# A change to a kernel

A Trainium2 kernel in raw Bass. Each change is traced through the code before it is run; then its result is given, and at the end why.

## The inputs

From the reference program:

~~~python
D_MODEL = 1024
BATCH = 1
SEQ = 512
DEPTH = 1
D_MIX = D_MODEL
HEAD_DIM = 64
ATTN_WIDTH = D_MIX // 2
CONV_WIDTH = D_MIX - ATTN_WIDTH
N_HEADS = ATTN_WIDTH // HEAD_DIM
N_KV_HEADS = 2
GQA_GROUP = N_HEADS // N_KV_HEADS
KV_WIDTH = N_KV_HEADS * HEAD_DIM
N_CONV_GROUPS = CONV_WIDTH // HEAD_DIM
WINDOW = 128
CONV_K = 3
IN_WIDTH = ATTN_WIDTH + 2 * KV_WIDTH + 3 * CONV_WIDTH
N_KEYS = 128
N_EXPERTS = N_KEYS * N_KEYS
PEER_HEADS = 8
PEER_TOPK = 16
D_KEY = 256
D_HALF = D_KEY // 2
PEER_CHUNK = 128
EPS = 1e-6
NEG = -1e30
GRID_W = 64
F32 = jnp.float32
HY_WIDTH = D_MODEL // 4
NA_HEAD_DIM = 64
NA_WIDTH = D_MODEL // 2
NA_HEADS = NA_WIDTH // NA_HEAD_DIM
POOL_WIDTH = D_MODEL // 4
POOL_WINDOWS = (2, 4, 8, 16)
POOL_GROUPS = len(POOL_WINDOWS)
POOL_GROUP_DIM = POOL_WIDTH // POOL_GROUPS
IN_WIDTH_2 = 3 * HY_WIDTH + 3 * NA_WIDTH + POOL_WIDTH
SHORT_CONV = 3
FILTER_EMB = 33
FILTER_BANDS = (FILTER_EMB - 1) // 2
FILTER_HIDDEN = 64
DECAY_FAST = 0.3
DECAY_SLOW = 1.5
def setup_inputs(seed=0):
    out = dict(first_inputs(seed))
    for name, value in second_inputs(seed + 1).items():
        if name != "x":
            out[name + "_2"] = value
    return out
def setup_inputs(seed=0):
    import zlib
    import numpy as np
    out = dict(_drawn_inputs(seed))
    spreads = {}
    factors = {'attn_sinks': 64.0,
     'attn_out_g': 3.065,
     'conv_out_g': 3.553,
     'norm2_g': 2.739,
     'norm1_g_2': 2.71,
     'hy_short_b_2': 2.717,
     'hy_f_b1_2': 3.338,
     'hy_f_b2_2': 3.04,
     'hy_f_freq_2': 5.482,
     'na_rpb_2': 7.916,
     'mix_norm_g_2': 3.263,
     'norm2_g_2': 4.824,
     'final_g_2': 8.749}
    for name, (base, spread) in spreads.items():
        noise = np.random.default_rng([zlib.crc32(name.encode()), seed]).standard_normal(out[name].shape)
        drawn = base * np.exp(spread * noise) if base else spread * noise
        out[name] = __import__('jax').numpy.asarray(drawn.astype(out[name].dtype))
    for name, factor in factors.items():
        out[name] = (out[name] * factor).astype(out[name].dtype)
    return out
~~~

## The kernel

This version passes the check below. Parts that the changes do not touch are left out, as marked.

~~~python
from contextlib import ExitStack
import concourse.bass as bass
import numpy as np
from concourse import mybir
F32 = mybir.dt.float32
U32 = mybir.dt.uint32
F32R = mybir.dt.float32r
ALU = mybir.AluOpType
ACT = mybir.ActivationFunctionType
AX = mybir.AxisListType
P = 128
T = 512
NT = T // P
D = 1024
# ... lines 15 to 17 left out
BANK = 512
# ... lines 19 to 21 left out
NKEY = 128
PH = 8
PK = 16
NC = 2 * PH
ETILES = NKEY
DENSE = T - P
SPAN = 64
SPANS = DENSE // SPAN
# ... lines 30 to 32 left out
NPAIR = NE // 2
class Steps:
    def __init__(self, eng, sem, base=0):
        self.eng, self.sem, self.base, self.n = eng, sem, base, 0
# ... lines 37 to 40 left out
class Scope(ExitStack):
    def __init__(self, nc, name):
        super().__init__()
        self.nc, self.name, self.sems = nc, name, []
        self.callback(self.free_semaphores)
    def free_semaphores(self):
        for sem in self.sems:
            self.nc.gpsimd.sem_clear(sem)
            self.nc.release_semaphore(sem)
    def sb(self, name, shape, dt=F32):
        return self.enter_context(self.nc.sbuf_tensor(f"{self.name}_{name}", shape, dt))
    def ps(self, name, shape, dt=F32):
        return self.enter_context(self.nc.psum_tensor(f"{self.name}_{name}", shape, dt))
    def sem(self, name):
        self.sems.append(self.nc.alloc_semaphore(f"{self.name}_{name}"))
        return self.sems[-1]
# ... lines 57 to 64 left out
def norm_phase(nc, name, ident, x, g_dram, width=D, groups=1, scale=None, shift=None,
# ... lines 66 to 68 left out
    with Scope(nc, name) as s:
# ... lines 70 to 81 left out
        dve_step, h_ready, turn_done, hi_ready, stored = (s.sem(n) for n in (
# ... lines 83 to 89 left out
        with nc.Block() as block:
            @block.sync
            def _(sp):
                sp.dma_start(g_rows[:], rows(g_dram, P)).then_inc(g_loaded, 16)
                if out_dram is not None:
                    for t in range(NT):
                        sp.wait_ge(h_ready, t + 1)
                        sp.dma_start(out_dram[t * P:(t + 1) * P, :], h[:, t, :]).then_inc(stored, 16)
                    sp.wait_ge(stored, 16 * NT)
# ... lines 99 to 168 left out
def product_phase(nc, name, chunks, width, extra_loads=()):
    RAW, SPLIT, PARTS = 6, 6, 4
    TILES = KD // PARTS
    pieces = [(n, h) for n in range(len(chunks)) for h in range(PARTS)]
    last_of = [PARTS * n + PARTS for n in range(len(chunks))]
    with Scope(nc, name) as s:
        raw = s.sb("raw", [P, RAW, TILES, width])
        split = s.sb("split", [P, SPLIT, 2, TILES, width], F32R)
        banks = s.ps("banks", [P, 8, BANK])
        loaded = [s.sem(f"loaded{i}") for i in range(RAW)]
# ... lines 179 to 186 left out
        with nc.Block() as block:
            @block.sync
            def _(sp):
                for p, (n, h) in enumerate(pieces):
                    if p >= RAW:
                        sp.wait_ge(lo_ready, p - RAW + 1)
                    for to, src in chunks[n][0](raw[:, p % RAW], slice(h * TILES, (h + 1) * TILES)):
                        sp.dma_start(to, src).then_inc(loaded[p % RAW], 16)
# ... lines 195 to 229 left out
            def _(act):
                def split_piece(p):
                    act.wait_ge(loaded[p % RAW], need[p])
# ... lines 233 to 235 left out
                    split_hi(nc.scalar, split[:, p % SPLIT, 0, :, cols], raw[:, p % RAW, :, cols]).then_inc(hi_ready, 1)
# ... lines 237 to 257 left out
def attention_phase(nc, name, ident, units, q_of, k_of, v_of, bias_of, o_of, keys_max, sinks=None,
# ... lines 259 to 261 left out
    with Scope(nc, name) as s:
# ... lines 263 to 277 left out
        with nc.Block() as block:
# ... lines 279 to 281 left out
            def _(pe):
                for i in range(n + 3):
# ... lines 284 to 298 left out
                    if i >= 3:
# ... lines 300 to 303 left out
                        values = v_of(*units[j])
                        for c, v in enumerate(values):
                            last = nc.tensor.matmul(out_ps[:, j % 2, 0:DH], expd_t[:, j % 2, c, :], v,
                                                    start=(c == 0), stop=(c == len(values) - 1))
# ... lines 308 to 416 left out
def ada_phase(nc, A, ada, extra_loads, ones):
    flat = ada[:].rearrange("p i d -> p (i d)")
    w = weight_tiles(A["w_ada"])
    SLOTS = 4
    n_rounds = 6 * D // BANK // SLOTS
    with Scope(nc, "ada") as s:
# ... lines 423 to 427 left out
        loaded = [s.sem(f"loaded{i}") for i in range(SLOTS)]
        c_loaded, b_loaded, extra_loaded, silu_ready, wide_ready, product_done, taken = (s.sem(n) for n in (
            "c_loaded", "b_loaded", "extra_loaded", "silu_ready", "wide_ready", "product_done", "taken"))
        with nc.Block() as block:
            @block.sync
            def _(sp):
                def load(i, j):
                    sp.dma_start(slots[:, j], w[:, :, bass.ds(i * (SLOTS * BANK) + j * BANK, BANK)]).then_inc(loaded[j], 16)
                sp.dma_start(c_col[:], A["c_col"]).then_inc(c_loaded, 16)
                for j in range(SLOTS):
                    load(0, j)
                    if j == 1:
                        sp.dma_start(flat, rows(A["b_ada"], P)).then_inc(b_loaded, 16)
                with sp.Fori(1, n_rounds) as i:
                    for j in range(SLOTS):
                        sp.wait_ge(taken, i * SLOTS + (j + 1 - SLOTS))
                        load(i, j)
# ... lines 445 to 448 left out
            def _(act):
                act.wait_ge(c_loaded, 16)
# ... lines 451 to 454 left out
            def _(pe):
                pe.wait_ge(wide_ready, 1)
                with pe.Fori(0, n_rounds) as i:
                    for j in range(SLOTS):
                        pe.wait_ge(loaded[j], i * 16 + 16)
# ... lines 460 to 464 left out
            def _(dve):
                nc.vector.memset(ones[:], 1.0)
                dve.wait_ge(b_loaded, 16)
                with dve.Fori(0, n_rounds) as i:
                    for j in range(SLOTS):
                        dve.wait_ge(product_done, i * SLOTS + (j + 1))
                        part = flat[:, bass.ds(i * (SLOTS * BANK) + j * BANK, BANK)]
                        nc.vector.tensor_tensor(part, banks[:, j, :], part, ALU.add).then_inc(taken, 1)
def first_projection(nc, A, h_t, feat, values):
# ... lines 474 to 477 left out
    with Scope(nc, "in1b") as s:
# ... lines 479 to 483 left out
        def token(t):
            return (P, P, lambda w_k, part, k: (h_t[:, part, k, t * P:(t + 1) * P], w_k[:, 256:384]), t % 2 == 0,
                    copy_to(values[:, t, :]))
# ... lines 487 to 506 left out
        with nc.Block() as block:
            @block.vector
            def _(dve):
                nc.vector.tensor_tensor(values[:], values[:],
# ... lines 511 to 533 left out
def out_projection(nc, name, w_dram, mix_t, x, bias_dram=None, gate=None):
    w = weight_tiles(w_dram)
    with Scope(nc, name + "b") as s:
        b_rows = s.sb("b_rows", [P, D])
        part = s.sb("part", [P, 2, BANK])
        def output(n, t):
            cols = slice(n * BANK, (n + 1) * BANK)
            def take(eng, bank, step):
                src = bank
                if gate is not None:
                    src = part[:, t % 2, :]
                    step(eng.tensor_tensor(src, bank, b_rows[:, cols], ALU.add))
                    step(eng.tensor_tensor(src, src, gate[:, cols], ALU.mult))
# ... lines 547 to 551 left out
def first_attention(nc, A, ident, feat, values, attn, beside):
    with Scope(nc, "att1c") as s:
# ... lines 554 to 556 left out
        loaded = s.sem("loaded")
        with nc.Block() as block:
            @block.sync
            def _(sp):
                sp.dma_start(mask[:], A["window_mask"]).then_inc(loaded, 16)
                sp.dma_start(sinks[:], rows(A["attn_sinks"], P)).then_inc(loaded, 16)
                sp.wait_ge(loaded, 32)
            @block.vector
            def _(dve):
                dve.wait_ge(loaded, 32)
# ... lines 567 to 570 left out
        attention_phase(
            nc, "att1", ident, units,
            q_of=lambda n, h: feat[part(h), h // 2, n * P:(n + 1) * P],
            k_of=lambda n, h: feat[part(h), 4 + h // 4, max(n - 1, 0) * P:(n + 1) * P],
            v_of=lambda n, h: [values[:, c, 64 * (h // 4):64 * (h // 4) + 64] for c in range(max(n - 1, 0), n + 1)],
# ... lines 576 to 587 left out
def peer_score_phase(nc, A, query_t, score):
    with Scope(nc, "score") as s:
        keys_t = s.sb("keys_t", [P, NC, NKEY])
        score_ps = s.ps("score_ps", [P, 8, 4, NKEY])
        loaded, scored, act_copied, dve_copied = (s.sem(x) for x in ("loaded", "scored", "act_copied", "dve_copied"))
        with nc.Block() as block:
            @block.sync
            def _(sp):
                for half in range(2):
                    sp.dma_start(keys_t[:, half::2, :], A[f"keys_t{half + 1}"]).then_inc(loaded, 16)
            @block.tensor
            def _(pe):
                pe.wait_ge(loaded, 32)
# ... lines 601 to 608 left out
            def copies(eng, copy, parity, copied):
                for g in range(parity, 4 * NT, 2):
                    eng.wait_ge(scored, g + 1)
                    copy(score[:, g // 4, 4 * (g % 4):4 * (g % 4) + 4, :], score_ps[:, g % 8, :, :]).then_inc(copied, 1)
# ... lines 613 to 618 left out
class ExpertDots:
    SLOTS = 2
    def __init__(self, nc, s, A, h_t, dots_dram):
        self.nc, self.A, self.h_t, self.dots_dram = nc, A, h_t, dots_dram
        n = self.SLOTS
        self.raw = s.sb("u_raw", [P, n, KD, P])
        self.split = s.sb("u_split", [P, n, 2, KD, P], F32R)
        self.gelu = s.sb("gelu", [P, n, DENSE])
        self.banks = s.ps("dot_ps", [P, n, BANK])
        self.loaded = [s.sem(f"u_loaded{i}") for i in range(n)]
        self.stored = [s.sem(f"dots_stored{i}") for i in range(n)]
        self.hi_ready, self.lo_ready, self.dotted, self.gelu_ready = (s.sem(x) for x in (
            "u_hi_ready", "u_lo_ready", "dotted", "gelu_ready"))
    def credits(self, eng, name):
        if name == "scalar":
            eng.sem_inc(self.gelu_ready, self.SLOTS)
            for sem in self.stored:
                eng.sem_inc(sem, 16)
        if name == "gpsimd":
            eng.sem_inc(self.lo_ready, self.SLOTS)
        if name == "tensor":
            eng.sem_inc(self.dotted, self.SLOTS)
    def load(self, sp, tile, turn, j):
        sp.wait_ge(self.lo_ready, tile + 1)
        sp.dma_start(self.raw[:, j], self.A["u_tiles"][bass.ds(tile, 1)].rearrange(
            "a p k e -> p (a k) e")).then_inc(self.loaded[j], 16)
    def split_scalar(self, act, tile, turn, j):
        act.wait_ge(self.loaded[j], turn * 16 + 16)
        act.wait_ge(self.dotted, tile + 1)
        split_hi(self.nc.scalar, self.split[:, j, 0], self.raw[:, j]).then_inc(self.hi_ready, 1)
    def split_pool(self, pool, tile, turn, j):
        pool.wait_ge(self.hi_ready, tile + 1)
        split_lo(self.nc.gpsimd, self.split[:, j, 1], self.raw[:, j],
                 self.split[:, j, 0]).then_inc(self.lo_ready, 1)
    def dot(self, pe, tile, turn, j):
        pe.wait_ge(self.lo_ready, tile + 1 + self.SLOTS)
        pe.wait_ge(self.gelu_ready, tile + 1)
        for k in range(KD):
            for i, (u_part, h_part) in enumerate(((0, 0), (0, 1), (1, 0))):
                last = self.nc.tensor.matmul(self.banks[:, j, 0:DENSE], self.split[:, j, u_part, k],
                                             self.h_t[:, h_part, k, T - DENSE:T],
                                             start=(k == 0 and i == 0), stop=(k == KD - 1 and i == 2))
        last.then_inc(self.dotted, 1)
    def activate(self, act, tile, turn, j):
        act.wait_ge(self.dotted, tile + 1 + self.SLOTS)
        act.wait_ge(self.stored[j], turn * 16 + 16)
        self.nc.scalar.activation(self.gelu[:, j], self.banks[:, j, 0:DENSE], ACT.Gelu).then_inc(self.gelu_ready, 1)
# ... lines 666 to 686 stand in the diff
        def turns(eng, body):
            with eng.Fori(0, n_turns // 2) as i:
                for b in range(2):
                    body(i * 2 + b, b, i)
# ... lines 691 to 732 stand in the diff
                    sparse.wait(dve, c)
                    if c >= 1:
                        dve.wait_ge(sparse.used, c)
# ... lines 736 to 754 stand in the diff
                    t, half = o // 2, o % 2
                    cols = slice(half * BANK, (half + 1) * BANK)
                    if o == 2:
                        dve.wait_ge(summed, 2 + n_turns)
                    step(nc.vector.tensor_tensor(part[:, o % 2, :], banks[:, o, :], gate[:, cols], ALU.mult))
                    nc.vector.tensor_tensor(x[:, t, cols], part[:, o % 2, :], x[:, t, cols], ALU.add)
# ... lines 761 to 768 stand in the diff
                                for half in range(2):
                                    last = nc.tensor.matmul(
                                        banks[:, 2 * (t + 1) + half, :], coef_split[:, b, c_part, a, t * P:(t + 1) * P],
                                        v[:, b, v_part, a, half * BANK:(half + 1) * BANK],
                                        start=(first and a == 0 and c_part == 0 and v_part == 0),
                                        stop=(final and a == 1 and c_part == 1), skip_group_check=True)
                    last.then_inc(summed, 1)
                pe.sem_inc(summed, 2)
                multiply(0, 0, first=True)
                multiply(1, 1)
                with pe.Fori(1, n_turns // 2 - 1) as i:
                    for b in range(2):
                        multiply(i * 2 + b, b)
                multiply(n_turns - 2, 0)
                multiply(n_turns - 1, 1, final=True)
HY, NA, PW = 256, 512, 256
FH = 64
# ... lines 786 to 792 left out
def second_projection(nc, A, h_t, feat, values):
# ... lines 794 to 797 left out
    def token(t):
        return (P, NA, lambda w_k, part, k: (h_t[:, part, k, t * P:(t + 1) * P], w_k[:, :]), t % 2 == 0,
                copy_to(values[:, t, :]))
    def cols(at, width):
        return lambda slot, tiles: [(slot[:, :, 0:width], w[:, tiles, at:at + width])]
    chunks, at, f = [], 0, 0
    for width in (512, 256, 512, 512):
        chunks.append((cols(at, width), [feature(P * j, f + j) for j in range(width // P)], slice(0, width)))
        at, f = at + width, f + width // P
    chunks.append((cols(at, NA), [token(t) for t in range(NT)], slice(0, NA)))
    chunks.append((cols(at + NA, PW), [feature(P * j, f + j) for j in range(PW // P)], slice(0, PW)))
    product_phase(nc, "in2", chunks, BANK)
def filter_phase(nc, A, even, odd, feat, pool_y):
    PAD = 8
    W = T + 2 * PAD
    with Scope(nc, "pool") as p, Scope(nc, "filt") as s:
# ... lines 814 to 828 left out
        turns = s.sb("turns", [FH, T])
# ... lines 830 to 834 left out
        loaded, hid_done, arg_ready, sine_ready, taps_done, dve_step = (s.sem(x) for x in (
            "loaded", "hid_done", "arg_ready", "sine_ready", "taps_done", "dve_step"))
        with nc.Block() as block:
            @block.sync
            def _(sp):
                for to, src in ((pos_t[:], A["pos_t"]), (w1[:], A["hy_f_w1_2"][0]), (w2[:], A["hy_f_w2_2"][0]),
# ... lines 841 to 845 left out
                    sp.dma_start(to, src).then_inc(loaded, 16)
# ... lines 847 to 868 left out
            def _(pe):
                pe.wait_ge(loaded, 16 * 8)
# ... lines 871 to 888 left out
            def _(dve):
                step = Steps(dve, dve_step)
                dve.wait_ge(loaded, 16 * 8)
                for i in range(2):
# ... lines 893 to 895 left out
                    step(nc.vector.tensor_scalar(turns[:], arg[:], 1.0 / TWO_PI, ROUND, ALU.mult, ALU.add))
                    step(nc.vector.tensor_scalar(turns[:], turns[:], ROUND, None, ALU.subtract))
                    for part in (PI_1, PI_2, PI_3):
                        step(nc.vector.scalar_tensor_tensor(out=arg[:], in0=turns[:], scalar=-part, in1=arg[:],
# ... lines 900 to 910 left out
def hyena_phase(nc, A, ident, feat, even, odd, hy_y):
    with Scope(nc, "hyen") as s:
# ... lines 913 to 927 left out
        part = s.sb("part", [P, NT, HY])
# ... lines 929 to 932 left out
        with nc.Block() as block:
# ... lines 934 to 941 left out
            def _(pe):
                pe.wait_ge(z_ready, 1)
                for c in range(2):
                    for t in range(NT):
                        last = nc.tensor.transpose(banks[:, c, t * P:(t + 1) * P], z[:, c, t * P:(t + 1) * P], ident[:])
# ... lines 947 to 1010 left out
def bias_table_phase(nc, A, table):
    DR, DC, GW = 15, 31, 64
    with Scope(nc, "bias") as s:
# ... lines 1014 to 1016 left out
        one, loaded, product_done, act_taken, dve_taken = (s.sem(x) for x in (
            "one", "loaded", "product_done", "act_taken", "dve_taken"))
        n = GW // 4
        with nc.Block() as block:
            @block.sync
            def _(sp):
                sp.dma_start(pick[:], A["bias_pick"]).then_inc(loaded, 16)
                sp.wait_ge(one, 1)
                sp.dma_start(bias[0:DC, :], A["rpb_t"]).then_inc(loaded, 16)
            @block.tensor
            def _(pe):
                pe.wait_ge(loaded, 32)
# ... lines 1029 to 1051 left out
def second_attention(nc, A, ident, feat, values, table, attn):
# ... lines 1053 to 1055 left out
    attention_phase(
        nc, "att2", ident, units,
        q_of=lambda t, h: feat[part(h), 6 + h // 2, t * P:(t + 1) * P],
        k_of=lambda t, h: feat[part(h), 10 + h // 2, :],
        v_of=lambda t, h: [values[:, c, DH * h:DH * h + DH] for c in range(NT)],
        bias_of=lambda t, h: table[:, h, (7 - 2 * t) * 64:(7 - 2 * t) * 64 + T],
        o_of=lambda t, h: attn[:, t, DH * h:DH * h + DH], keys_max=T)
class ExpertPieces:
    FIRST, MORE = 6, 6
    UNITS = 24
    SIZE = FF
    def __init__(self, nc, s, A):
        self.A = A
        self.slots = [s.sb(f"raw_first{i}", [P, self.SIZE]) for i in range(self.FIRST)]
        self.loaded = [s.sem(f"piece_loaded{i}") for i in range(self.FIRST + self.MORE)]
    def more(self, s):
        self.slots += [s.sb(f"raw_more{i}", [P, self.SIZE]) for i in range(self.MORE)]
    def load(self, sp, i, u, e):
        if u < 16:
            m, k = ("gate", "up")[u // 8], u % 8
            src = self.A[f"w_{m}_2"][0, 2 * i + e, k * P:(k + 1) * P, :]
        else:
            src = self.A["w_down_2"][0, 2 * i + e].rearrange("(p j) n -> p j n", p=P)[
                :, 2 * (u - 16):2 * (u - 16) + 2, :].rearrange("p j n -> p (j n)")
        slot = (2 * u + e) % (self.FIRST + self.MORE)
        sp.dma_start(self.slots[slot][:], src).then_inc(self.loaded[slot], 16)
def router_phase(nc, A, ident, h_t, h_dram, gate_dram, token_dram, xs_t, token_f, gate, pieces):
    with Scope(nc, "rout") as s:
# ... lines 1084 to 1096 left out
        xs = s.sb("xs", [P, NPAIR, D])
# ... lines 1098 to 1104 left out
        gathered = [s.sem(f"gathered{i}") for i in range(NPAIR)]
        with nc.Block() as block:
            @block.sync
            def _(sp):
                sp.dma_start(w[:], weight_tiles(A["w_router_2"][0])).then_inc(w_loaded, 16)
                for c in range(pieces.FIRST):
                    pieces.load(sp, 0, c // 2, c % 2)
# ... lines 1112 to 1115 left out
                sp.dma_start(gate[:], gate_dram.rearrange("(i e) s -> (e s) i", e=2),
# ... lines 1117 to 1121 left out
            def _(pe):
# ... lines 1123 to 1131 left out
                for t in range(NT):
                    last = nc.tensor.transpose(aff_ps[:, t * P:(t + 1) * P], aff[:, t, :], ident[:])
                last.then_inc(turned, 1)
                for g in range(2 * NPAIR):
                    i, half = g // 2, g % 2
                    pe.wait_ge(gathered[i], 16)
                    if g >= 4:
                        pe.wait_ge(xs_taken, g - 3)
                    for j in range(4):
                        c = 4 * half + j
                        last = nc.tensor.transpose(turn_ps[:, g % 4, j, :], xs[:, i, c * P:(c + 1) * P], ident[:])
# ... lines 1143 to 1154 left out
            def _(pool):
                pool.wait_ge(token_ready, 1)
                for i in range(NPAIR):
                    nc.gpsimd.indirect_dma_start(
                        out=xs[:, i, :], out_offset=None, in_=h_dram,
                        in_offset=bass.IndirectOffsetOnAxis(ap=token_u[:, i:i + 1], axis=0)).then_inc(gathered[i], 16)
# ... lines 1161 to 1185 left out
def moe_phase(nc, A, ident, xs_t, token_f, gate, x, pieces):
    KF = FF // P
    UNITS = pieces.UNITS
    RAW = pieces.FIRST + pieces.MORE
    assert (2 * UNITS) % RAW == 0
    with Scope(nc, "moe") as s:
# ... lines 1192 to 1195 left out
        y = s.sb("y", [P, D])
# ... lines 1197 to 1212 left out
        with nc.Block() as block:
            @block.sync
            def _(sp):
                sp.dma_start(iota[:], rows(A["iota512"], P)).then_inc(iota_loaded, 16)
                for i in range(NPAIR):
                    for u in range(UNITS):
                        n = i * UNITS + u
                        for e in range(2):
# ... lines 1221 to 1224 left out
                            pieces.load(sp, i, u, e)
            @block.tensor
            def _(pe):
# ... lines 1228 to 1237 left out
                def turn(i, n):
# ... lines 1239 to 1241 left out
                    for j in range(4):
                        last = nc.tensor.transpose(turn_ps[:, n % 2, j, :], hid_rows[:, :, 4 * n + j], ident[:])
                    last.then_inc(turned, 1)
                for i in range(NPAIR):
                    for u in range(UNITS):
                        q = i * UNITS + u
                        for e in range(2):
                            slot = (2 * q + e) % RAW
                            pe.wait_ge(pieces.loaded[slot], 16 * ((2 * q + e) // RAW + 1))
# ... lines 1251 to 1264 left out
                        else:
                            if u == 16:
                                for n in range(2):
                                    turn(i, n)
# ... lines 1269 to 1272 left out
                            for k in range(2):
                                j = (u - 16) * 2 + k
                                for half in range(2):
                                    for e in range(2):
                                        last = nc.tensor.matmul(
                                            y_ps[of(e), half, :], hid_t[:, j, of(e)],
                                            w[e][:, k * D + half * BANK:k * D + (half + 1) * BANK],
# ... lines 1280 to 1283 left out
                        if u in (16, 17):
                            turn(i, u - 14)
# ... lines 1286 to 1311 left out
            def _(dve):
                def build_spread(i):
                    if i >= 1:
                        dve.wait_ge(spread_done, i * 8)
                    nc.vector.tensor_scalar(spread[:], iota[:], token_f[:, i:i + 1], gate[:, i:i + 1],
# ... lines 1317 to 1339 left out
class Order:
    def __init__(self, eng, sem):
        self.eng, self.sem, self.n = eng, sem, 0
# ... lines 1343 to 1349 left out
class SparseTokens:
    NR = 4
    def __init__(self, nc, s, rows_dram, expert, name, gathered):
        self.nc, self.rows_dram, self.expert, self.gathered = nc, rows_dram, expert, gathered
        self.rows = s.sb(f"{name}_rows", [P, self.NR, D])
        self.used = s.sem(f"{name}_used")
    def gather(self, pool, c):
        b = c % self.NR
        if c >= self.NR:
            pool.wait_ge(self.used, c - self.NR + 1)
        self.nc.gpsimd.indirect_dma_start(
            out=self.rows[:, b, :], out_offset=None, in_=self.rows_dram,
# ... lines 1362 to 1368 stand in the diff
    PER_SPAN = SPAN // SET
    PARTS = 8
    PART = NKEY // PARTS
    at = NT * NC * NKEY
    with Scope(nc, "peer") as s:
        cand = shared[:, at:at + PH * PK * PK].rearrange("p (h i j) -> p h i j", h=PH, i=PK)
        at += PH * PK * PK
        hot = shared[:, at:at + PH * PK * PK].rearrange("p (s i) -> p s i", i=PK)
        at += PH * PK * PK
        shifted = shared[:, at:at + NT * PH * PK].rearrange("p (t h k) -> p t h k", t=NT, h=PH)
        at += NT * PH * PK
        expd = shared[:, at:at + NT * PH * PK].rearrange("p (n k) -> p n k", k=PK)
        stage = shared[:].rearrange("p (b e t) -> p b e t", b=2, e=NKEY)
# ... lines 1382 to 1391 left out
        choice_t = s.sb("choice_t", [P, 3, DENSE])
# ... lines 1393 to 1397 left out
        sparse = SparseTokens(nc, s, A["peer_u"], expert, "u", gathered)
# ... lines 1399 to 1401 left out
         hot2_ready, gated, product_done, staged, h_ready, slot_gelu_ready) = (s.sem(x) for x in (
             "iota_loaded", "order", "shift_ready", "exp_ready", "expert_ready", "choice_ready", "turned",
             "choice_turned", "hot1_ready", "hot2_ready", "gated", "product_done", "staged", "h_ready",
             "slot_gelu_ready"))
        stored = [s.sem(f"stored{b}") for b in range(2)]
        LEFT = ETILES - FIRST
        after_tile = [LAG + 4 * n // 3 for n in range(SETS)]
# ... lines 1409 to 1415 stand in the diff
                sp.dma_start(iota[:], rows(A["iota"], P)).then_inc(iota_loaded, 16)
                with sp.Fori(0, CHOICE) as i:
                    for j in range(2):
                        dots.load(sp, i * 2 + j, i, j)
                def store_part(span, part):
                    if part == 0:
                        sp.wait_ge(staged, PER_SPAN * (span + 1))
                    sp.dma_start(weight_dram[span, :, part * PART:(part + 1) * PART, :],
                                 stage[:, span % 2, part * PART:(part + 1) * PART, :]).then_inc(stored[span % 2], 16)
                part = 0
                for r in range(LEFT):
                    dots.load(sp, FIRST + r, (FIRST + r) // 2, r % 2)
                    while part < PARTS * SPANS and r >= after_tile[PER_SPAN * (part // PARTS + 1) - 1] + 4 + part % PARTS:
                        store_part(part // PARTS, part % PARTS)
                        part += 1
# ... lines 1431 to 1436 stand in the diff
            @block.gpsimd
            def _(pool):
                dots.credits(pool, "gpsimd")
                with pool.Fori(0, CHOICE - 1) as i:
                    for j in range(2):
                        dots.split_pool(pool, i * 2 + j, i, j)
                for r in range(-2, LEFT):
                    dots.split_pool(pool, FIRST + r, (FIRST + r) // 2, r % 2)
                    if r == -1:
                        pool.wait_ge(expert_ready, 1)
                        for c in range(sparse.NR):
                            sparse.gather(pool, c)
                    for c in slots_of(r):
                        if c >= sparse.NR:
                            sparse.gather(pool, c)
            @block.tensor
            def _(pe):
                dots.credits(pe, "tensor")
                with pe.Fori(0, CHOICE) as i:
                    for j in range(2):
                        dots.dot(pe, i * 2 + j, i, j)
                for r in range(LEFT):
                    dots.dot(pe, FIRST + r, (FIRST + r) // 2, r % 2)
                    if r == 1:
                        pe.wait_ge(choice_ready, 1)
                        for i in range(3):
                            for t in range(1, NT):
                                last = nc.tensor.transpose(banks[:, i, (t - 1) * P:t * P], choice[:, i, t, :], ident[:])
# ... lines 1465 to 1476 left out
            def _(act):
                dots.credits(act, "scalar")
                nc.scalar.preload_act_table(ACT.Gelu)
                dots.split_scalar(act, 0, 0, 0)
                dots.split_scalar(act, 1, 0, 1)
                with act.Fori(0, CHOICE - 1) as i:
                    for j in range(2):
                        dots.split_scalar(act, i * 2 + (j + 2), i + 1, j)
                        dots.activate(act, i * 2 + j, i, j)
# ... lines 1486 to 1491 left out
                def stage_set(n):
                    span, to = n // PER_SPAN, (n % PER_SPAN) * SET
                    act.wait_ge(product_done, n + 1)
                    if span >= 2 and to == 0:
                        act.wait_ge(stored[span % 2], 16 * PARTS * (span // 2))
# ... lines 1497 to 1500 left out
                for r in range(-2, LEFT):
                    if r + 2 < LEFT:
                        dots.split_scalar(act, FIRST + r + 2, (FIRST + r) // 2 + 1, r % 2)
                    dots.activate(act, FIRST + r, (FIRST + r) // 2, r % 2)
# ... lines 1505 to 1512 left out
                act.wait_ge(sparse.used, P)
                nc.scalar.activation(slot_gelu[:], slot_dot[:], ACT.Gelu).then_inc(slot_gelu_ready, 1)
            @block.vector
            def _(dve):
# ... lines 1517 to 1519 left out
                nc.vector.tensor_copy(h_ps[:].rearrange("p a n -> p (a n)"), h_row[:]).then_inc(h_ready, 1)
# ... lines 1521 to 1537 left out
                for t in range(NT):
                    for c in range(0, NC, 2):
                        best16([(val[:, c + a, :], idx[:, c + a, :], score[:, t, c + a, :]) for a in range(2)])
# ... lines 1541 to 1549 left out
                    for i, (op, by) in enumerate(((ALU.logical_shift_right, 4), (ALU.bitwise_and, 15))):
# ... lines 1551 to 1558 left out
                        step(nc.vector.tensor_reduce(choice[:, i, t, :], hot, AX.X, ALU.add))
# ... lines 1560 to 1563 left out
                    if t == 0:
                        step(nc.vector.scalar_tensor_tensor(out=expert_f[:], in0=choice[:, 0, 0, :], scalar=float(NKEY),
                                                            in1=choice[:, 1, 0, :], op0=ALU.mult, op1=ALU.add))
                        nc.vector.tensor_copy(expert[:], expert_f[:]).then_inc(expert_ready, 1)
# ... lines 1568 to 1571 left out
                nc.vector.tensor_tensor(
                    choice[:, 2].rearrange("p t (h k) -> p (t h) k", h=PH), expd,
                    total_inv[:].unsqueeze(2).to_broadcast([P, NT * PH, PK]), ALU.mult).then_inc(choice_ready, 1)
                for i in range(3):
                    dve.wait_ge(turned, i + 1)
                    nc.vector.tensor_copy(choice_t[:, i, :], banks[:, i, 0:DENSE]).then_inc(choice_turned, 1)
# ... lines 1578 to 1583 left out
                for r in range(LEFT):
# ... lines 1585 to 1588 left out
                        hot_of(hot1, 0, n).then_inc(hot1_ready, 1)
                        hot_of(hot2, 1, n).then_inc(hot2_ready, 1)
                    for c in slots_of(r):
                        slot(nc, dve, sparse, c, h_ps, slot_dot)
                dve.wait_ge(slot_gelu_ready, 1)
                nc.vector.tensor_tensor(slot_coef[:], slot_gelu[:], choice[:, 2, 0, :], ALU.mult)
def slot(nc, dve, sparse, c, h_ps, slot_dot):
    sparse.wait(dve, c)
# ... lines 1597 to 1602 stand in the diff
        if name in taps:
            with Scope(nc, "tap" + name) as s:
                done = s.sem("done")
                with nc.Block() as block:
                    @block.sync
                    def _(sp):
                        sp.dma_start(taps[name], buf[:].bitcast(F32)).then_inc(done, 16)
                        sp.wait_ge(done, 16)
    h_dram = nc.dram_tensor("h_rows", (T, D), F32, kind="Internal").ap()
    dots_dram = nc.dram_tensor("expert_dots", (ETILES, P, DENSE), F32, kind="Internal").ap()
    weight_dram = nc.dram_tensor("expert_weights", (SPANS, NKEY, NKEY, SPAN), F32, kind="Internal").ap()
    gate_dram = nc.dram_tensor("gate_list", (NE, CAP), F32, kind="Internal").ap()
    token_dram = nc.dram_tensor("token_list", (NE, CAP), F32, kind="Internal").ap()
    with Scope(nc, "all") as g:
        x = g.sb("x", [P, NT, D])
        ident = g.sb("ident", [P, P])
        halves = g.sb("halves", [P, P])
        ones = g.sb("ones", [P, P])
        u_gathered, v_gathered = ([g.sem(f"{n}_gathered{i}") for i in range(SparseTokens.NR)] for n in "uv")
        with Scope(nc, "one") as b1:
            gate2 = b1.sb("gate2", [P, D])
            h_row = b1.sb("h_row", [P, D])
            expert = b1.sb("expert", [P, P], U32)
            slot_coef = b1.sb("slot_coef", [P, P])
            acts = b1.sb("acts", [P, 2, KD, T], F32R)
            with Scope(nc, "adas") as b0:
                ada = b0.sb("ada", [P, 6, D])
                shift1, scale1, gate1, shift2, scale2 = (ada[:, i, :] for i in range(5))
                ada_phase(nc, A, ada, ((ident[:], A["ident"]), (halves[:], A["halves"]),
                                       (x[:], A["x"][0].rearrange("(t p) d -> p t d", p=P))), ones)
                tap("ada", ada)
                with nc.Block() as block:
                    @block.scalar
                    def _(act):
                        nc.scalar.copy(gate2[:], ada[:, 5, :])
                norm_phase(nc, "n1", ident, x, A["norm1_g"], scale=scale1, shift=shift1, to_t=acts)
                tap("h_t", acts)
                with Scope(nc, "mixin") as mi:
                    feat = mi.sb("feat", [P, 18, T])
                    values = mi.sb("values", [P, NT, P])
                    first_projection(nc, A, acts, feat, values)
# ... lines 1644 to 1646 left out
                    with Scope(nc, "a1") as a:
                        attn = a.sb("attn", [P, NT, NH * DH])
                        with Scope(nc, "cv") as c:
                            first_attention(nc, A, ident, feat, values, attn, gated_conv(nc, c, A, feat, conv_y))
                        tap("attn", attn)
                        norm_phase(nc, "an", ident, attn, A["attn_out_g"], width=NH * DH, groups=NH, to_t=acts)
                    load_columns(nc, "cg", conv_gain, A["conv_out_g_col"])
                    column_norm_phase(nc, "cn", [[(conv_y[:, i, :], conv_gain[:, i:i + 1], 4 + i)] for i in range(4)],
                                      halves[:], DH, acts)
                tap("mix_t", acts)
                out_projection(nc, "out1", A["w_out"], acts, x, A["b_out"], gate1)
                tap("x1", x)
                norm_phase(nc, "n2", ident, x, A["norm2_g"], scale=scale2, shift=shift2, to_t=acts, first_row=h_row)
            with Scope(nc, "pe") as p:
                choice = p.sb("choice", [P, 3, NT, P])
# ... lines 1662 to 1674 stand in the diff
            acts = b2.sb("acts", [P, 2, KD, T], F32R)
            norm_phase(nc, "n3", ident, x, A["norm1_g_2"][0], to_t=acts)
            gain = b2.sb("gain", [P, KD])
            load_columns(nc, "mg", gain, A["mix_norm_g_col"])
            feat = b2.sb("feat", [P, 16, T])
            values = b2.sb("values", [P, NT, NA])
            second_projection(nc, A, acts, feat, values)
            tap("feat2", feat)
            with Scope(nc, "hy") as hy:
                hy_y = hy.sb("hy_y", [P, 2, T])
                pool_y = hy.sb("pool_y", [P, 2, T])
                with Scope(nc, "ev") as ev:
# ... lines 1687 to 1690 left out
                    hyena_phase(nc, A, ident, feat, even, odd, hy_y)
# ... lines 1692 to 1695 left out
            with Scope(nc, "a2") as a:
                attn = a.sb("attn", [P, NT, NA])
                with Scope(nc, "bt") as bt:
                    table = bt.sb("table", [P, NH, 16 * 64])
                    bias_table_phase(nc, A, table)
                    second_attention(nc, A, ident, feat, values, table, attn)
                tap("attn2", attn)
                norm_phase(nc, "an2", ident, attn, A["mix_norm_g_2"][0, HY:HY + NA], width=NA, to_t=acts, t_chunk0=2)
# ... lines 1704 to 1707 left out
        token_f, gate = g.sb("token_f", [P, NPAIR]), g.sb("gate", [P, NPAIR])
        pieces = ExpertPieces(nc, g, A)
        with Scope(nc, "ro") as r:
            acts = r.sb("acts", [P, 2, KD, T], F32R)
            norm_phase(nc, "n4", ident, x, A["norm2_g_2"][0], to_t=acts, out_dram=h_dram)
            router_phase(nc, A, ident, acts, h_dram, gate_dram, token_dram, xs_t, token_f, gate, pieces)
        tap("token_f", token_f)
        tap("gate", gate)
        moe_phase(nc, A, ident, xs_t, token_f, gate, x, pieces)
        tap("x4", x)
        norm_phase(nc, "no", ident, x, A["final_g_2"], out_dram=out[0])
def load_columns(nc, name, dst, columns_dram):
    with Scope(nc, name) as s:
        loaded = s.sem("loaded")
        with nc.Block() as block:
            @block.sync
            def _(sp):
                sp.dma_start(dst[:], columns_dram).then_inc(loaded, 16)
                sp.wait_ge(loaded, 16)
def shape_tables():
    f = np.float32
    c = {}
    c["ident"] = np.eye(P, dtype=f)
# ... lines 1731 to 1741 left out
    turn = (band * ang).astype(f).astype(np.float64)
    c["pos_t"] = np.ascontiguousarray(np.concatenate([t, np.cos(turn), -np.sin(turn)], -1).T.astype(f))
# ... lines 1744 to 1748 left out
    turn = np.pi * ((2 * np.arange(T)[None, :] + 1) * np.arange(T)[:, None] % (4 * T)) / (2 * T)
    c["dft_cos"], c["dft_sin"] = np.cos(turn).astype(f), np.sin(turn).astype(f)
    c["dft_cos_t"] = np.ascontiguousarray(c["dft_cos"].T)
    c["dft_sin_t"] = np.ascontiguousarray(c["dft_sin"].T)
    at = np.arange(T)
    c["pool_inv"] = np.stack([1.0 / (np.clip(at + w // 2, 0, T) - np.clip(at - w // 2, 0, T))
# ... lines 1755 to 1764 left out
PLAIN = ["x", "w_ada", "b_ada", "norm1_g", "w_in", "b_in", "attn_sinks", "attn_out_g", "w_out",
         "b_out", "norm2_g", "w_query", "peer_u", "peer_v", "final_g", "norm1_g_2", "w_in_2", "hy_f_w1_2",
# ... lines 1767 to 1785 left out
def kernel(**inputs):
# ... lines 1787 to 1792 left out
    out = nc.dram_tensor("out", (1, T, D), F32, kind="ExternalOutput").ap()
# ... lines 1794 to 1796 left out
~~~

## The check

Each version is built for the chip and then run in the instruction-level simulator with its race detector on. The run must end, and the outputs must be finite and agree with the reference within bounds. A version can fail by a data race, a semaphore race, a deadlock, NaN or inf, wrong values, a read of memory that it has not written, or a refusal by the build. The simulator fills memory that was never written with NaN and refuses most reads of bytes that still belong to an earlier tile.

## Change 1, to the kernel above

~~~diff
--- before.py
+++ after.py
@@ -666,21 +666,18 @@
         act.wait_ge(self.gelu_ready, tile + 1 + self.SLOTS)
         act.dma_start(self.dots_dram[bass.ds(tile, 1)].rearrange("a e t -> e (a t)"),
                       self.gelu[:, j]).then_inc(self.stored[j], 16)
-def peer_value_phase(nc, A, dots_dram, weight_dram, x, gate, expert, slot_coef, gathered):
+def peer_value_phase(nc, A, dots_dram, weight_dram, x, gate, expert, slot_coef, gathered, values):
     DT = DENSE // P
     with Scope(nc, "val") as s:
-        v_raw = s.sb("v_raw", [P, 2, 2, D])
+        v_raw, dot, weight, coef, part = values.raw, values.dot, values.weight, values.coef, values.part
         v = s.sb("v", [P, 2, 2, 2, D], F32R)
-        dot = s.sb("dot", [P, 2, 2, DENSE])
-        weight = s.sb("weight", [P, 2, SPANS, 2, SPAN])
-        coef = s.sb("coef", [P, 2, 2, DENSE])
         coef_split = s.sb("coef_split", [P, 2, 2, 2, DENSE], F32R)
-        part = s.sb("part", [P, 2, BANK])
         sparse = SparseTokens(nc, s, A["peer_v"], expert, "v", gathered)
         banks = s.ps("banks", [P, 8, BANK])
         sparse_sum = banks[:, 0:2, :].rearrange("p a n -> p (a n)")
-        v_loaded = [s.sem(f"v_loaded{i}") for i in range(2)]
-        c_loaded = [s.sem(f"c_loaded{i}") for i in range(2)]
+        v_loaded = values.loaded
+        dot_loaded = [s.sem(f"dot_loaded{i}") for i in range(2)]
+        weight_loaded = [s.sem(f"weight_loaded{i}") for i in range(2)]
         v_hi, v_lo, coef_ready, coef_hi, coef_lo, summed, dve_step, zeroed = (s.sem(x_) for x_ in (
             "v_hi", "v_lo", "coef_ready", "coef_hi", "coef_lo", "summed", "dve_step", "zeroed"))
         n_turns = ETILES // 2
@@ -691,42 +688,43 @@
         with nc.Block() as block:
             @block.sync
             def _(sp):
-                def load(turn, b, i):
-                    sp.wait_ge(v_lo, turn + 1)
-                    sp.dma_start(v_raw[:, b], A["peer_v"][bass.ds(turn * (2 * P), 2 * P), :].rearrange(
-                        "(a e) d -> e a d", e=P)).then_inc(v_loaded[b], 16)
-                    sp.wait_ge(coef_ready, turn * 2 + 2)
-                    sp.dma_start(dot[:, b], dots_dram[bass.ds(turn * 2, 2)].rearrange(
-                        "a e t -> e a t")).then_inc(c_loaded[b], 16)
-                    sp.dma_start(weight[:, b].rearrange("p s a t -> p s (a t)"),
-                                 weight_dram[:, :, bass.ds(turn * 2, 2), :].rearrange(
-                                     "s b a t -> b s (a t)")).then_inc(c_loaded[b], 16)
-                turns(sp, load)
+                for turn in range(n_turns):
+                    b = turn % 2
+                    if turn >= 2:
+                        sp.wait_ge(v_lo, turn - 1)
+                        values.load_rows(sp, turn, b, turn // 2)
+                        sp.wait_ge(coef_ready, 2 * (turn - 1))
+                    if turn % 2 == 0:
+                        pair = turn // 2
+                        sp.dma_start(weight[:, pair % 2].rearrange("p s a t -> p s (a t)"),
+                                     weight_dram[:, :, 2 * turn:2 * turn + 4, :].rearrange(
+                                         "s b a t -> b s (a t)")).then_inc(weight_loaded[pair % 2], 16)
+                    sp.dma_start(dot[:, b], dots_dram[2 * turn:2 * turn + 2].rearrange(
+                        "a e t -> e a t")).then_inc(dot_loaded[b], 16)
             @block.scalar
             def _(act):
                 def split(turn, b, i):
                     act.wait_ge(v_loaded[b], i * 16 + 16)
                     act.wait_ge(summed, turn + 1)
                     split_hi(nc.scalar, v[:, b, 0], v_raw[:, b]).then_inc(v_hi, 1)
-                    act.wait_ge(coef_ready, turn * 2 + 6)
+                    act.wait_ge(coef_ready, turn * 2 + 2)
                     split_hi(nc.scalar, coef_split[:, b, 0], coef[:, b]).then_inc(coef_hi, 1)
                 turns(act, split)
             @block.gpsimd
             def _(pool):
-                pool.sem_inc(v_lo, 2)
                 for c in range(sparse.NR):
                     sparse.gather(pool, c)
                 for turn in range(n_turns):
                     b = turn % 2
                     pool.wait_ge(v_hi, turn + 1)
                     split_lo(nc.gpsimd, v[:, b, 1], v_raw[:, b], v[:, b, 0]).then_inc(v_lo, 1)
-                    for c in range(2 * turn + sparse.NR - 2, 2 * turn + sparse.NR):
+                    for c in range(2 * turn + sparse.NR - 4, 2 * turn + sparse.NR - 2):
                         if sparse.NR <= c < P:
                             sparse.gather(pool, c)
+                for c in range(P - 2, P):
+                    sparse.gather(pool, c)
             @block.vector
             def _(dve):
-                dve.sem_inc(coef_ready, 4)
-                dve.sem_inc(coef_lo, 2)
                 nc.vector.memset(sparse_sum, 0.0).then_inc(zeroed, 1)
                 dve.wait_ge(zeroed, 1)
                 def add_slot(c):
@@ -736,19 +734,29 @@
                     nc.vector.scalar_tensor_tensor(
                         out=sparse_sum, in0=sparse.rows[:, c % sparse.NR, :], scalar=slot_coef[:, c:c + 1],
                         in1=sparse_sum, op0=ALU.mult, op1=ALU.add).then_inc(sparse.used, 1)
-                for turn in range(n_turns):
-                    b = turn % 2
-                    dve.wait_ge(c_loaded[b], 32 * (turn // 2 + 1))
-                    dve.wait_ge(coef_lo, turn + 1)
+                def coefficients(turn):
+                    b, pair = turn % 2, turn // 2
+                    dve.wait_ge(dot_loaded[b], 16 * (turn // 2 + 1))
+                    dve.wait_ge(weight_loaded[pair % 2], 16 * (pair // 2 + 1))
+                    if turn >= 2:
+                        dve.wait_ge(coef_lo, turn - 1)
                     for a in range(2):
                         nc.vector.tensor_tensor(
                             coef[:, b, a].rearrange("p (s t) -> p s t", s=SPANS),
                             dot[:, b, a].rearrange("p (s t) -> p s t", s=SPANS),
-                            weight[:, b, :, a, :], ALU.mult).then_inc(coef_ready, 1)
-                    add_slot(2 * turn)
+                            weight[:, pair % 2, :, 2 * (turn % 2) + a, :], ALU.mult).then_inc(coef_ready, 1)
+                coefficients(0)
+                for turn in range(n_turns):
+                    b = turn % 2
                     dve.wait_ge(coef_hi, turn + 1)
                     split_lo(nc.vector, coef_split[:, b, 1], coef[:, b], coef_split[:, b, 0]).then_inc(coef_lo, 1)
-                    add_slot(2 * turn + 1)
+                    if turn + 1 < n_turns:
+                        coefficients(turn + 1)
+                    if turn >= 1:
+                        add_slot(2 * turn - 2)
+                        add_slot(2 * turn - 1)
+                add_slot(P - 2)
+                add_slot(P - 1)
                 step = Steps(dve, dve_step)
                 dve.wait_ge(sparse.used, P)
                 for o in range(8):
@@ -761,8 +769,8 @@
             @block.tensor
             def _(pe):
                 def multiply(turn, b, first=False, final=False):
-                    pe.wait_ge(v_lo, turn + 3)
-                    pe.wait_ge(coef_lo, turn + 3)
+                    pe.wait_ge(v_lo, turn + 1)
+                    pe.wait_ge(coef_lo, turn + 1)
                     for a in range(2):
                         for t in range(DT):
                             for c_part, v_part in ((0, 0), (0, 1), (1, 0)):
@@ -1362,7 +1370,7 @@
             in_offset=bass.IndirectOffsetOnAxis(ap=self.expert[:, c:c + 1], axis=0)).then_inc(self.gathered[b], 16)
     def wait(self, eng, c):
         eng.wait_ge(self.gathered[c % self.NR], 16 * (c // self.NR + 1))
-def peer_first_phase(nc, A, ident, dots, shared, score, choice, h_row, expert, slot_coef, weight_dram, gathered):
+def peer_first_phase(nc, A, ident, dots, shared, score, choice, h_row, expert, slot_coef, weight_dram, gathered, values):
     CHOICE, LAG, SET = 28, 4, 8
     SETS = DENSE // SET
     FIRST = 2 * CHOICE
@@ -1409,7 +1417,7 @@
         def set_of(r):
             return after_tile.index(r) if r in after_tile else None
         def slots_of(r):
-            return range(P * r // LEFT, P * (r + 1) // LEFT)
+            return range(min(P, P * r // (LEFT - 5)), min(P, P * (r + 1) // (LEFT - 5)))
         with nc.Block() as block:
             @block.sync
             def _(sp):
@@ -1431,6 +1439,10 @@
                 while part < PARTS * SPANS:
                     store_part(part // PARTS, part % PARTS)
                     part += 1
+                    if part == PARTS * (SPANS - 1):
+                        sp.wait_ge(stored[0], 16 * PARTS * (SPANS // 2))
+                        for turn in range(2):
+                            values.load_rows(sp, turn, turn, 0)
                 for b in range(2):
                     sp.wait_ge(stored[b], 16 * PARTS * (SPANS // 2))
                     sp.wait_ge(dots.stored[b], 16 + 16 * ETILES // 2)
@@ -1597,6 +1609,23 @@
     nc.vector.tensor_tensor_reduce(
         out=sparse.rows[:, c % sparse.NR, :], in0=sparse.rows[:, c % sparse.NR, :], in1=h_ps[:].rearrange("p a n -> p (a n)"), scale=1.0,
         scalar=0.0, op0=ALU.mult, op1=ALU.add, accum_out=slot_dot[:, c:c + 1]).then_inc(sparse.used, 1)
+class ValueRows:
+    def __init__(self, nc, s, A, shared):
+        self.A = A
+        at = 0
+        def room(n):
+            nonlocal at
+            at += n
+            return shared[:, at - n:at]
+        self.raw = room(4 * D).rearrange("p (b a d) -> p b a d", b=2, a=2)
+        self.dot = room(4 * DENSE).rearrange("p (b a t) -> p b a t", b=2, a=2)
+        self.coef = room(4 * DENSE).rearrange("p (b a t) -> p b a t", b=2, a=2)
+        self.weight = room(8 * DENSE).rearrange("p (b s a t) -> p b s a t", b=2, s=SPANS, a=4)
+        self.part = room(2 * BANK).rearrange("p (o n) -> p o n", o=2)
+        self.loaded = [s.sem(f"v_loaded{i}") for i in range(2)]
+    def load_rows(self, sp, turn, b, i):
+        sp.dma_start(self.raw[:, b], self.A["peer_v"][bass.ds(turn * (2 * P), 2 * P), :].rearrange(
+            "(a e) d -> e a d", e=P)).then_inc(self.loaded[b], 16)
 def program(nc, A, out, taps=None):
     taps = taps or {}
     def tap(name, buf):
@@ -1662,13 +1691,14 @@
                 shared = p.sb("shared", [P, 2 * NT * NC * NKEY])
                 score = shared[:, 0:NT * NC * NKEY].rearrange("p (t c n) -> p t c n", t=NT, c=NC)
                 query_t = shared[:, NT * NC * NKEY:].rearrange("p (c t) -> p c t", c=NC)
+                values = ValueRows(nc, p, A, shared)
                 query_projection(nc, A, acts, query_t)
                 peer_score_phase(nc, A, query_t, score)
                 with Scope(nc, "dots") as d:
                     dots = ExpertDots(nc, d, A, acts, dots_dram)
-                    peer_first_phase(nc, A, ident, dots, shared, score, choice, h_row, expert, slot_coef, weight_dram, u_gathered)
+                    peer_first_phase(nc, A, ident, dots, shared, score, choice, h_row, expert, slot_coef, weight_dram, u_gathered, values)
                     tap("choice", choice)
-            peer_value_phase(nc, A, dots_dram, weight_dram, x, gate2[:], expert, slot_coef, v_gathered)
+                peer_value_phase(nc, A, dots_dram, weight_dram, x, gate2[:], expert, slot_coef, v_gathered, values)
             norm_phase(nc, "nf", ident, x, A["final_g"], keep=x)
             tap("x2", x)
         with Scope(nc, "two") as b2:
~~~

### Trace

1. The diff, hunk by hunk.
- `peer_value_phase` head: `v_raw`, `dot`, `weight`, `coef` and `part` become views held by `values`. `v_loaded` becomes `values.loaded`, and `c_loaded` is split into `dot_loaded` and `weight_loaded`.
- sync block: a static loop over turns loads rows only for `turn >= 2`, weights once per two turns, and dots every turn. The opening credits on `v_lo`, `coef_ready` and `coef_lo` go, with thresholds shifted.
- gpsimd: gathers are issued two slots later, and the last two come after the loop.
- vector: `coefficients(turn)` runs one turn ahead, and `add_slot` runs one turn late.
- tensor: thresholds on `v_lo` and `coef_lo` go from `turn + 3` to `turn + 1`.
- `peer_first_phase`: a new `values` argument, `slots_of` compressed to `LEFT - 5` rounds, and `load_rows` calls added in the trailing store loop.
- `ValueRows`: carves `shared` and owns `v_loaded`. `program` builds it in scope `pe` and moves the value phase inside that scope.

2. Layout of `ValueRows` in floats per partition: `raw` 0..4095, `dot` 4096..5631, `coef` 5632..7167, `weight` 7168..10239, `part` 10240..11263. `shared` has 2*4*16*128 = 16384. All views fit. `stage` views the same 16384 as two halves of 8192, so `raw` lies wholly in `stage[:, 0]`, which serves spans 0, 2 and 4.

3. Is the early write of `raw` safe against stores that still read `stage[:, 0]`? The guard is `sp.wait_ge(stored[0], 16 * PARTS * (SPANS // 2))` = 16*8*3 = 384, which is every part of the three even spans. The Trainium skill says that only the full increment of 16 per DMA means its data landed, and 384 is the sum of all 24 of them. Every writer of half 0 has finished by then, since the span 4 stores wait for `staged`. Where that guard is reached, it suffices.

4. When is it reached? Constants: `CHOICE, LAG, SET = 28, 4, 8`, so FIRST = 56, LEFT = 128 - 56 = 72, DENSE = 384, SETS = 48, PER_SPAN = 8, SPANS = 6, PARTS = 8. The new test is `if part == PARTS * (SPANS - 1)`, that is `part == 40`, after `part += 1` in the trailing `while part < PARTS * SPANS`. For it to hold, the trailing loop must be entered with part at most 39.

5. The loop `for r in range(LEFT)` also stores parts, under `r >= after_tile[PER_SPAN * (part // PARTS + 1) - 1] + 4 + part % PARTS`, with `after_tile[n] = LAG + 4 * n // 3`.
- Span 0: after_tile[7] = 4 + 9 = 13, so part 0 goes at r = 17 and part 7 at r = 24.
- Span 3: after_tile[31] = 4 + 41 = 45, so parts 24..31 go at r = 49..56.
- Span 4: after_tile[39] = 4 + 156//3 = 56, so parts 32..39 go at r = 60..67. After r = 67, part = 40.
- Span 5: after_tile[47] = 4 + 188//3 = 66, so part 40 goes at r = 70 and part 41 at r = 71.
The last r is 71, so the loop ends with part = 42. The value 40 is taken inside this loop, whose body has no `load_rows`.

6. The trailing loop starts at part = 42, stores parts 42..47, and tests part = 43, 44, 45, 46, 47, 48. None equals 40. The lines with `sp.wait_ge(stored[0], ...)` and `values.load_rows(sp, turn, turn, 0)` are therefore never emitted. The count depends on Python constants alone, not on timing.

7. Does anything else load rows for turns 0 and 1? In the value phase, `values.load_rows(sp, turn, b, turn // 2)` stands under `if turn >= 2`. Those are the only callers in the diff, and `self.loaded` belongs to the new class. So `values.loaded[0]` and `loaded[1]` stand at 0 on entry to the value phase.

8. Value phase, by engine.
- sync: turn 0 issues weight pair 0 and dot 0, turn 1 issues dot 1, and turn 2 does `sp.wait_ge(v_lo, 1)` before its `load_rows`.
- scalar: turn 0 does `act.wait_ge(v_loaded[0], 16)`, while the semaphore is 0. It never reaches `v_hi` or `coef_hi`.
- gpsimd: issues four gathers, then `pool.wait_ge(v_hi, 1)`. Only the blocked scalar engine increments `v_hi`, so `v_lo` stays 0.
- vector: memset, `coefficients(0)` giving `coef_ready` = 2, then `dve.wait_ge(coef_hi, 1)`, blocked.
- tensor: `pe.sem_inc(summed, 2)`, then `pe.wait_ge(v_lo, 1)`, blocked.
The cycle is sync on `v_lo`, gpsimd on `v_hi`, scalar on `v_loaded[0]`, and that one on sync's turn 2. No increment breaks it.

9. Is the first phase reached and finished beforehand? The changed `slots_of` gives P*r // 67: r = 0 gives slots 0..0 (128//67 = 1), r = 33 gives 63..63 (4224//67 = 63, 4352//67 = 64), and r = 66 gives 126..127. Every slot occurs once and r >= 67 gives none. For negative r the pool filter `c >= sparse.NR` drops everything. Gather c waits for `used` >= c - 3, meaning slot c - 4, which sits two or three rounds earlier. No new cycle shows there, though the lines that order the vector engine's hot sets are left out.

10. Could a wrong access come before the hang? `dot` 0 and 1 (4096..5631) and `weight` pair 0 (7168..8703) overwrite both stage halves. The first phase ends with `sp.wait_ge(stored[b], 16 * PARTS * (SPANS // 2))` for both b, so all 48 stores have landed. The weight copy covers 6 spans * 4 keys * 64 = 1536 elements on both sides. `coefficients(0)` waits for both loads and writes `coef`, separate from them. `raw` is never read, because the scalar engine stops at its wait.

11. Space in the value phase, from the visible buffers: x 16384 + three squares 1536 + gate2 and h_row 8192 + expert and slot_coef 1024 + acts 32768 + choice 6144 + shared 65536 + v 32768 + coef_split 12288 + rows 16384 = 193024 bytes. That is under the about 208 KiB (212992) the Trainium skill's SBUF page calls usable, by some 19 KiB. Declarations in omitted lines are unknown, but no refusal shows.

12. The steady-state credits, briefly: sync turn 2 reuses `raw` slot 0 after `v_lo` >= 1, the split of turn 0, and `coef` is rewritten at turn 2 after `coef_lo` >= 1. The weight slot for pair 2 (turn 4) is reloaded after `coef_ready` >= 6, turns 0..2 only. Pair 2 takes slot 0, last used by turns 0 and 1, so this closes.

13. Weighing: the one fault found is certain on every schedule. The test for part 40 stands in a loop entered at 42, the first two row loads vanish, and the value phase should stop with all five engines waiting. Nothing visible should fail sooner. The forecast is a deadlock.

Verdict before the run: it deadlocks (chance of passing: 2 in 100).

### Result

The version deadlocked.

~~~text
DeadlockException: Deadlock detected!
simulate(): machine quiescent with 9 timeline(s) still parked — deadlock:
  Core 0: PL waits for ACT, ACT waits for SP, SP waits for PL.
  The program has branches, so an instruction said to be still to come may never run.
  Core 0: PL is stuck at I-10012 (TensorTensor, kernel.py:60): val_v_hi (Sem249) is 0 and must be >= 1. ACT I-9977 (TensorCopy, kernel.py:58) would add 1, but comes 1 instruction after I-18882, where ACT is stuck; 1 more instruction would add to it.
  Core 0: ACT is stuck at I-18882 (FusedRegOps, just before kernel.py:58): pe_v_loaded0 (Sem198) is 0 and must be >= 16. SP I-9682 (DMACopy, kernel.py:1627) would add 16, but SP is stuck at it; 30 more instructions would add to it.
  Core 0: SP is stuck at I-9682 (DMACopy, kernel.py:1627): val_v_lo (Sem250) is 0 and must be >= 1. PL I-10012 (TensorTensor, kernel.py:60) would add 1, but PL is stuck at it; 63 more instructions would add to it.
  Core 0: PE is stuck at I-11506 (EventSemaphore, just before kernel.py:778): val_v_lo (Sem250) is 0 and must be >= 1. PL I-10012 (TensorTensor, kernel.py:60) would add 1, but PL is stuck at it; 63 more instructions would add to it.
  Core 0: DVE is stuck at I-10652 (TensorTensor, kernel.py:60): val_coef_hi (Sem252) is 0 and must be >= 1. ACT I-9983 (TensorCopy, kernel.py:
~~~

## Trying a fix

Steps 4 to 8 found the reported fault: pe_v_loaded0 (Sem198) stays 0 against ACT's 16, because the test for part 40 is never true. PL then lacks val_v_hi, and SP and PE lack val_v_lo. A repair must issue both row loads on every path. A second slip is hidden: at turn 63 the pool loop gathers 126 and 127, and its tail repeats them.

~~~diff
--- before.py
+++ after.py
@@ -722,6 +722,4 @@
                         if sparse.NR <= c < P:
                             sparse.gather(pool, c)
-                for c in range(P - 2, P):
-                    sparse.gather(pool, c)
             @block.vector
             def _(dve):
@@ -1440,8 +1438,7 @@
                     store_part(part // PARTS, part % PARTS)
                     part += 1
-                    if part == PARTS * (SPANS - 1):
-                        sp.wait_ge(stored[0], 16 * PARTS * (SPANS // 2))
-                        for turn in range(2):
-                            values.load_rows(sp, turn, turn, 0)
+                sp.wait_ge(stored[0], 16 * PARTS * (SPANS // 2))
+                for turn in range(2):
+                    values.load_rows(sp, turn, turn, 0)
                 for b in range(2):
                     sp.wait_ge(stored[b], 16 * PARTS * (SPANS // 2))
~~~

The two loads now follow the trailing store loop unconditionally, after all 24 stores from stage half 0, so `v_loaded[0]` and `v_loaded[1]` each reach 16. With the tail gone, gathers 4 to 127 are issued once each, and no repeated gather overwrites rows in use. The two early loads may still be in flight when the first phase ends, but they touch only `raw`, and their semaphores outlive that phase. The remaining risk is a fault resting on left-out lines. Chance of passing: 88 in 100.

The patched version passed the check.

The run confirms that both hunks together pass; the patched version was not run on a chip. It cures the deadlock: `values.loaded[0]` and `values.loaded[1]` each get their first 16. Neither hunk ran alone, so the need for the pool hunk rests on the code. The row loads now follow parts 42 to 47, giving up some intended overlap with span 5's stores; directly after the `for r in range(LEFT)` loop would also serve.

## Why change 1 failed

A one-off action tied to a counter value exists only if the loop that tests it meets that value. Before the change, `turns(sp, load)` loaded the rows of every turn, 0 and 1 included, behind the credit `pool.sem_inc(v_lo, 2)`, so no load depended on the part count.

A chip would hang as well: by the code, every increment of `values.loaded[0]` stands behind a wait of the same cycle.

The trace in hindsight. The forecast was right. Steps 5 and 6 decided it, and step 8 gives the cycle that the message prints.

Step 1 is false where it says "the last two come after the loop". With NR = 4 the loop's range is 2*turn to 2*turn + 1, so turn 63 already gathers 126 and 127. The tail `for c in range(P - 2, P)` gathers them again, held only by `used` >= 123 and 124. That refill is likely a race with `add_slot(126)` and `add_slot(127)`; no run had it without the first fault.

Step 9 rests partly on left-out vector lines, and says so. The failing run settles that the first phase ended. The passing run of the patched version bears out step 12's account of the later turns.

To carry over. When a one-off action is tied to a counter value inside a drain loop, compute the counter's value on entry from the main loop's constants. If the value was passed earlier, the action is never emitted, and a wait that counts on it is left to later increments, which may stand behind that same wait.
